# A change to a kernel

A Trainium2 kernel in Tile. Each change is traced through the code before it is run; then its result is given, and at the end why.

## The inputs

From the reference program:

~~~python
D_MODEL = 1024
BATCH = 1
SEQ = 256
DEPTH = 2
N_MIXERS = 2
N_POOL_GROUPS = 4
POOL_GROUP = D_MODEL // N_POOL_GROUPS
POOL_WINDOWS = (2, 4, 8, 16)
N_HEADS = 16
QK_NOPE = 64
QK_ROPE = 32
V_HEAD = 64
Q_LORA = D_MODEL // 4
KV_LORA = D_MODEL // 8
ROPE_THETA = 10000.0
D_FF = 11 * D_MODEL // 4
Q_BLOCK = 128
EPS = 1e-6
N_MOD = 9
N_POOL_LAYERS = (DEPTH + 1) // 2
N_MLA_LAYERS = DEPTH // 2
ATTN_SCALE = (QK_NOPE + QK_ROPE) ** -0.5
kernel_name = "hybrid_pool_mla_macaron_encoder"
_drawn_inputs = setup_inputs
def setup_inputs(seed: int = 0) -> dict:
    key = jax.random.key(seed)
    ks = jax.random.split(key, 20)
    n = jax.random.normal
    f32 = jnp.float32
    return {
        "x": n(ks[0], (BATCH, SEQ, D_MODEL), f32),
        "c": n(ks[1], (BATCH, D_MODEL), f32),
        "ada_w": n(ks[2], (DEPTH, D_MODEL, N_MOD * D_MODEL), f32) * (0.5 * D_MODEL ** -0.5),
        "ada_b": n(ks[3], (DEPTH, N_MOD * D_MODEL), f32) * 0.01,
        "norm_g": 1.0 + 0.05 * n(ks[4], (DEPTH, 6, D_MODEL), f32),
        "ffn_w_in": n(ks[5], (DEPTH, 2, D_MODEL, 2 * D_FF), f32) * D_MODEL ** -0.5,
        "ffn_w_out": n(ks[6], (DEPTH, 2, D_FF, D_MODEL), f32) * D_FF ** -0.5,
        "pool_w": n(ks[7], (N_POOL_LAYERS, N_POOL_GROUPS, POOL_GROUP, POOL_GROUP), f32) * POOL_GROUP ** -0.5,
        "pool_b": n(ks[8], (N_POOL_LAYERS, N_POOL_GROUPS, POOL_GROUP), f32) * 0.01,
        "pool_scale": 1.0 + 0.05 * n(ks[9], (N_POOL_LAYERS, D_MODEL), f32),
        "mla_w_in": n(ks[10], (N_MLA_LAYERS, D_MODEL, Q_LORA + KV_LORA + QK_ROPE), f32) * D_MODEL ** -0.5,
        "mla_q_norm": 1.0 + 0.05 * n(ks[11], (N_MLA_LAYERS, Q_LORA), f32),
        "mla_kv_norm": 1.0 + 0.05 * n(ks[12], (N_MLA_LAYERS, KV_LORA), f32),
        "mla_w_uq": n(ks[13], (N_MLA_LAYERS, Q_LORA, N_HEADS, QK_NOPE + QK_ROPE), f32) * Q_LORA ** -0.5,
        "mla_w_uk": n(ks[14], (N_MLA_LAYERS, KV_LORA, N_HEADS, QK_NOPE), f32) * KV_LORA ** -0.5,
        "mla_w_uv": n(ks[15], (N_MLA_LAYERS, KV_LORA, N_HEADS, V_HEAD), f32) * KV_LORA ** -0.5,
        "mla_w_o": n(ks[16], (N_MLA_LAYERS, N_HEADS * V_HEAD, D_MODEL), f32) * (N_HEADS * V_HEAD) ** -0.5,
    }
def setup_inputs(seed=0):
    import zlib
    import numpy as np
    out = dict(_drawn_inputs(seed))
    spreads = {}
    factors = {'pool_b': 4.215, 'mla_q_norm': 5.6}
    for name, (base, spread) in spreads.items():
        noise = np.random.default_rng([zlib.crc32(name.encode()), seed]).standard_normal(out[name].shape)
        drawn = base * np.exp(spread * noise) if base else spread * noise
        out[name] = __import__('jax').numpy.asarray(drawn.astype(out[name].dtype))
    for name, factor in factors.items():
        out[name] = (out[name] * factor).astype(out[name].dtype)
    return out
~~~

## The kernel

This version passes the check below. Parts that the changes do not touch are left out, as marked.

~~~python
import math
from contextlib import ExitStack
import numpy as np
import concourse.bass as bass
import concourse.tile as tile
from concourse import mybir
from concourse.masks import make_identity
from concourse._compat import with_exitstack
F32 = mybir.dt.float32
F32R = mybir.dt.float32r
AF = mybir.ActivationFunctionType
ALU = mybir.AluOpType
AX = mybir.AxisListType
P = 128
D = 1024
S = 256
NT = S // P
KD = D // P
DFF = 2816
CW = 256
NCH = DFF // CW
# ... lines 22 to 56 left out
):
    nc = tc.nc
    PSUM = bass.MemoryType.PSUM
    cpool = ctx.enter_context(tc.tile_pool(name="const", bufs=1))
    hlp = ctx.enter_context(tc.tile_pool(name="hl", bufs=N_HL))
    rawp = ctx.enter_context(tc.tile_pool(name="raw", bufs=N_RAW))
    rowp = ctx.enter_context(tc.tile_pool(name="row", bufs=2))
    smallp = ctx.enter_context(tc.tile_pool(name="small", bufs=2))
    statp = ctx.enter_context(tc.tile_pool(name="stat", bufs=4))
    psum = ctx.enter_context(tc.tile_pool(name="psum", bufs=2, space=PSUM))
# ... lines 67 to 69 left out
        return rawp.tile([P, 2048], F32, tag="raw", name=name)
    def tr_tile(name):
        return psum.tile([P, 512], F32, tag="tr", name=name)
    def acc_tile(t, name):
        return [psum.tile([P, 512], F32, tag=f"acc{t}{hf}", name=f"{name}_{hf}", bufs=1) for hf in range(2)]
    def hT_tile(t, part, name):
        return rowp.tile([P, KD, P], F32R, tag=f"hT{part}{t}", name=name, bufs=1)
# ... lines 77 to 79 left out
    def mm3(ps, lh, ll, rh, rl, first, last):
        nc.tensor.matmul(ps, lhsT=lh, rhs=rh, start=first, stop=False)
        nc.tensor.matmul(ps, lhsT=lh, rhs=rl, start=False, stop=False)
        nc.tensor.matmul(ps, lhsT=ll, rhs=rh, start=False, stop=last)
    def warm(n, tag, bufs):
        scratch = psum.tile([P, 512], F32, tag=tag, name="warm", bufs=bufs)
# ... lines 86 to 90 left out
    c_col = cpool.tile([P, KD], F32, name="c_col")
    nc.sync.dma_start(c_col, c_in.rearrange("o (p k) -> p (o k)", k=KD))
# ... lines 93 to 104 left out
    sc = cpool.tile([P, KD], F32, name="sc")
# ... lines 106 to 133 left out
    class Bulk:
        def __init__(self):
# ... lines 136 to 140 left out
            self.after = []
        def add(self, key, load, high, low):
            self.tasks.append((key, load, high, low))
# ... lines 144 to 176 left out
        def low_part(self, key, a, b, last, *rest):
            i = self.index(key)
            self.tasks[i][3](a, b, *rest)
            if last:
                assert i == self.done
                self.done += 1
                self.advance()
# ... lines 184 to 191 left out
        def finish_pe(self, n=99):
            self.after += [f() for f in self.fin[:n]]
            self.fin = self.fin[n:]
        def finish(self, n=99):
            self.finish_pe(n)
            for f in self.after:
                f()
            self.after = []
    bulk = Bulk()
    def split_work(name, st, put, width=2048):
        def high(lo_=0, hi_=width):
            if lo_ == 0:
                st.append(hl_tile(f"{name}H"))
            nc.scalar.copy(st[1][:, lo_:hi_], st[0][:, lo_:hi_])
        put_done = []
        def low(lo_=0, hi_=width, engine=nc.vector):
            if not put_done:
                st.append(hl_tile(f"{name}L"))
            raw, h, lo = st
            engine.tensor_sub(lo[:, lo_:hi_], raw[:, lo_:hi_], h[:, lo_:hi_].bitcast(F32))
            if not put_done:
                put_done.append(put(h, lo))
        return high, low
    mods = {}
    held = {}
    def ada_vector(layer, m, finish, hold=None, prefetch=None):
        st = {}
        wv = ada_w[layer].rearrange("(p k) n -> p k n", k=KD)
        def load(q):
            def go():
                if q == 1 and prefetch is not None:
                    prefetch()
                raw = raw_tile(f"ada{layer}{m}{q}")
                nc.sync.dma_start(
                    raw.rearrange("p (k n) -> p k n", k=2), wv[:, 2 * q : 2 * q + 2, m * D : (m + 1) * D]
                )
                st[q] = raw
            return go
        def compute(q):
            def go(j0=0, j1=2, n0=0, n1=D):
                rv = st[q].rearrange("p (k n) -> p k n", k=2)
                if q == 0 and j0 == 0:
                    st["acc"] = rowp.tile([P, D], F32, tag="acc", name=f"aacc{layer}{m}", bufs=3)
                acc = st["acc"]
                for j in range(j0, j1):
                    ada_step(acc[:, n0:n1], rv[:, j, n0:n1], 2 * q + j)
                if q == 3 and j1 == 2:
                    if hold is None:
                        bulk.fin += finish.parts(acc) if hasattr(finish, "parts") else [lambda: finish(acc)]
                    else:
                        held[hold] = lambda *args: finish(acc, *args)
            return go
        return [(("ada", layer, m, q), load(q), None, compute(q)) for q in range(4)]
    def ada_half(layer, m, hf, accs, pieces=(1, 1)):
        st = {}
        wv = ada_w[layer].rearrange("(p k) n -> p k n", k=KD)
        c0 = m * D + hf * 512
        def load(q):
            def go():
                raw = raw_tile(f"adah{m}{hf}{q}")
                rv = raw.rearrange("p (k n) -> p k n", k=4)
                for k in range(0, 4, 4 // pieces[q]):
                    ks = slice(k, k + 4 // pieces[q])
# ... lines 255 to 257 left out
        def compute(q):
            def go():
                rv = st.pop(q).rearrange("p (k n) -> p k n", k=4)
                if m not in accs:
                    accs[m] = rowp.tile([P, D], F32, tag="acc", name=f"aacc{layer}{m}", bufs=3)
# ... lines 263 to 265 left out
                if q == 1:
                    bulk.fin.append(lambda: finish_cols(layer, m, range(hf * 4, hf * 4 + 4))(acc))
# ... lines 268 to 273 left out
            nc.vector.scalar_tensor_tensor(acc, w, sc[:, k : k + 1], acc, op0=ALU.mult, op1=ALU.add)
    def finish_cols(layer, m, js=range(KD)):
        def go(acc, ps=None):
            ps = tr_tile(f"ps_mod{layer}{m}") if ps is None else ps
            j0, n = js[0], len(js)
            for j in js:
                nc.tensor.matmul(
                    ps[:, j : j + 1],
                    lhsT=acc[:, (j - j0) * P : (j - j0 + 1) * P],
                    rhs=ones[:, 0:1],
                    start=True,
                    stop=True,
                )
            if (layer, m) not in mods:
                mods[layer, m] = cpool.tile([P, KD], F32, name=f"mod{layer}{m}")
            col = mods[layer, m][:, j0 : j0 + n]
            b = C_B + layer * 72 + m * KD + j0
            def after():
                nc.vector.tensor_add(col, ps[:, j0 : j0 + n], cols[:, b : b + n])
                if m % 3 == 1:
                    g = (layer * 6 + 2 * (m // 3)) * KD + j0
                    nc.vector.scalar_tensor_tensor(col, col, 1.0, cols[:, g : g + n], op0=ALU.add, op1=ALU.mult)
            return after
        return go
    def finish_turned(layer, m):
        def parts(acc):
            def part(hf):
                ps = tr_tile(f"ps_turn{layer}{m}{hf}")
                for j in range(4):
                    c0 = (hf * 4 + j) * P
                    nc.tensor.transpose(ps[:, j * P : (j + 1) * P], acc[:, c0 : c0 + P], ident)
                if hf == 0:
                    mods[layer, m] = cpool.tile([P, KD], F32, name=f"mod{layer}{m}")
                col = mods[layer, m]
                def after():
                    nc.vector.reduce_sum(col[:, hf * 4 : hf * 4 + 4], ps.rearrange("p (j q) -> p j q", j=4), axis=AX.X)
                    if hf == 1:
                        b = C_B + layer * 72 + m * KD
                        nc.vector.tensor_add(col, col, cols[:, b : b + KD])
                        if m % 3 == 1:
                            g = (layer * 6 + 2 * (m // 3)) * KD
                            nc.vector.scalar_tensor_tensor(
                                col, col, 1.0, cols[:, g : g + KD], op0=ALU.add, op1=ALU.mult
                            )
                return after
            return [lambda: part(0), lambda: part(1)]
        def finish(acc):
            raise AssertionError
        finish.parts = parts
        return finish
    def shift_scale(layer, sub, held_ones=()):
# ... lines 325 to 334 stand in the diff
        def prefetch():
            for hf in range(2):
                for ap in (
                    ada_b[layer : layer + 1, m * D + hf * 512 : m * D + (hf + 1) * 512],
                    norm_g[layer, 2 * sub + 1 : 2 * sub + 2, hf * 512 : (hf + 1) * 512],
                ):
                    r = rowp.tile([P, 512], F32, tag="bc", name="bc", bufs=4)
                    nc.sync.dma_start(r, ap.to_broadcast([P, 512]))
                    rows.append(r)
        def half(acc, dst, hf, ps, halves=None, staged=None):
            sl = slice(hf * 512, (hf + 1) * 512)
            src = acc[:, hf * 512 : (hf + 1) * 512]
            if halves is None:
                nc.tensor.matmul(ps, lhsT=ones, rhs=src, start=True, stop=True)
            else:
                for i, part in enumerate(halves):
                    nc.tensor.matmul(ps, lhsT=ones_r, rhs=part, start=i == 0, stop=i == 1)
            if staged is not None:
                staged.append(lambda: nc.scalar.copy(dst[:, sl], ps))
            def after():
                nc.vector.tensor_add(dst[:, sl], ps if staged is None else dst[:, sl], rows[2 * hf])
                nc.vector.scalar_tensor_tensor(
                    dst[:, sl], dst[:, sl], 1.0, rows[2 * hf + 1], op0=ALU.add, op1=ALU.mult
                )
            return after
        def row_tile():
            mods[layer, m] = rowp.tile([P, D], F32, tag="G", name=f"G{layer}{sub}", bufs=1)
            return mods[layer, m]
        def finish(acc, banks, staged=None, turns=None):
            dst = row_tile()
            afters = [None, None]
            def sums(hf):
                afters[hf] = half(acc, dst, hf, banks[hf], staged=staged)
            if turns is None:
                sums(0)
                sums(1)
            else:
                turns += [lambda: sums(0), lambda: sums(1)]
            def after(halves):
                for hf in halves:
                    afters[hf]()
            return after
        def parts(acc):
            st = []
            def part(hf):
                if hf == 0:
                    st.append(row_tile())
                return half(acc, st[0], hf, tr_tile(f"ps_row{layer}{m}{hf}"), splits[hf])
            splits = [None, None]
            for hf in range(2) if in_parts else ():
                pair = [rowp.tile([P, 512], F32R, tag="hs", name=f"row{x}", bufs=4) for x in "HL"]
# ... lines 386 to 388 left out
        finish.parts = parts
        return ada_vector(layer, m, finish, hold, prefetch)
# ... lines 391 to 415 left out
    def post_add(t, y, norm, G, last=False):
        r, tmp, early = norm
        s2 = None if last else statp.tile([P, 2], F32, tag="ss", name="s2")
        for hf in range(2):
# ... lines 420 to 425 left out
            if last:
# ... lines 427 to 430 left out
    def post(t, y, weight, G, last=False):
        return post_add(t, y, post_norm(t, y, weight, G), G, last)
# ... lines 433 to 440 left out
    def turn_half(t, hf, xr, ps=None):
        ps = tr_tile(f"ps_h{t}{hf}") if ps is None else ps
# ... lines 443 to 446 left out
    def mod_half(t, hf, ps, hT, layer, sub, on_act, own=False):
# ... lines 448 to 476 left out
    def pre(t, xr, layer, sub, mid=nop, banks=(None, None)):
        hT = new_hT(t)
        h0, l0, _ = mod_half(t, 0, turn_half(t, 0, xr, banks[0]), hT, layer, sub, True)
        h1, l1, _ = mod_half(t, 1, turn_half(t, 1, xr, banks[1]), hT, layer, sub, False)
# ... lines 481 to 486 left out
    class FFN:
# ... lines 488 to 497 left out
        def task_in(self, c, q):
            st = []
            def load():
                raw = raw_tile(f"wi{c}{q}")
                self.load_in(raw, c, q)
                st.append(raw)
# ... lines 504 to 512 left out
        def task_out(self, c):
            wo = ffn_w_out[self.layer, self.fi].rearrange("(a p) d -> p a d", p=P)
            st = []
            def load():
                raw = raw_tile(f"wo{c}")
                nc.sync.dma_start(raw.rearrange("p (a d) -> p a d", a=2), wo[:, 2 * c : 2 * c + 2, :])
                st.append(raw)
# ... lines 520 to 522 left out
        def plan(self, ada, first_chunk=0, extra_out=None, last=NCH - 1):
            ada = list(ada)
            slots = list(range(max(2, first_chunk - 1), last))
            per = {c: len(ada) * (i + 1) // len(slots) - len(ada) * i // len(slots) for i, c in enumerate(slots)}
            seq = []
            take = lambda n: [ada.pop(0) for _ in range(min(n, len(ada)))]
            if extra_out is not None:
                seq += [self.task_out(extra_out)]
            for c in range(first_chunk, NCH):
                if c == 2:
                    seq += [self.task_out(1)]
                seq += [self.task_in(c, 0), self.task_in(c, 1)]
                n = per.get(c - 1, 0)
                seq += take(n // 2)
                if c > 0 and c != 2:
                    seq += [self.task_out(c - 1)]
                seq += take(n - n // 2)
            seq += take(len(ada)) + [self.task_out(NCH - 1)]
            for t in seq:
                bulk.add(*t)
# ... lines 543 to 550 left out
        def mm_in(self, ps, c, t, hT, ks):
            hh, hl = hT
            for k in ks:
                wh, wl = self.wi[c, k // 4]
                mm3(ps, hh[:, k, :], hl[:, k, :], wh[:, k % 4, :], wl[:, k % 4, :], k == 0, k == KD - 1)
# ... lines 556 to 561 left out
        def inn(self, c, t, hT, mid=nop):
            ps = psum.tile([P, 512], F32, tag="in", name=f"in{c}{t}")
            self.mm_in(ps, c, t, hT, range(4))
            mid()
            self.mm_in(ps, c, t, hT, range(4, KD))
# ... lines 567 to 576 left out
        def outt(self, c, t, mid=nop):
            if t not in self.acc:
                self.acc[t] = acc_tile(t, f"acc{t}")
            acc = self.acc[t]
            gh, gl = self.st.pop((c, t))
# ... lines 582 to 596 left out
        def head(self, hT0, chain1):
# ... lines 598 to 608 left out
            bulk.low_part(wo0, 0, 1024, False)
            next(c1)
            bulk.low_part(wo0, 1024, 2048, True)
# ... lines 612 to 627 left out
        def head_first(self, hT, h0, halves):
            pss = {}
            for c in range(3):
                if c > 0:
                    a = acc_tile(c - 1, f"first{c}")
                for t in range(NT):
                    pss[c, t] = psum.tile([P, 512], F32, tag="in", name=f"in0{t}") if c == 0 else a[t]
# ... lines 635 to 642 left out
            def rest(c, t):
                if c == 0:
                    hh, hl = hT[t]
                    wh, wl = self.wi[0, 1]
                    for lh, w in ((hh, wh), (hl, wh), (hh, wl)):
                        for k in range(4, KD):
                            nc.tensor.matmul(
                                pss[c, t], lhsT=lh[:, k, :], rhs=w[:, k % 4, :], start=False,
                                stop=lh is hh and w is wl and k == KD - 1,
                            )
                else:
                    self.mm_in(pss[c, t], c, t, hT[t], range(4, KD))
# ... lines 655 to 683 left out
        def unit(self, c, t, hT):
# ... lines 685 to 694 left out
            self.pend_out.append(self.pend_tr.pop(0))
            self.pend_tr.append((c, t))
            if len(self.pend_out) > 1:
                self.outt(*self.pend_out.pop(0))
            bulk.finish(min(summed, 1))
# ... lines 700 to 703 left out
        def tail(self, hT, post0, pre0, after, next_weights, nxt=None, between=nop, between2=(nop, nop), silu_done=nop):
# ... lines 705 to 708 left out
            while len(self.pend_out) > 1:
                self.outt(*self.pend_out.pop(0))
# ... lines 711 to 714 left out
            bulk.finish()
# ... lines 716 to 726 left out
            xr = after(s2)
# ... lines 728 to 738 left out
    def pool_task():
        st = []
        def load():
# ... lines 742 to 745 left out
            st.append(raw)
        def put(h, lo):
            pool_st["w"] = (h.rearrange("p (k n) -> p k n", k=KD), lo.rearrange("p (k n) -> p k n", k=KD))
# ... lines 749 to 756 left out
    def pool_map(t, hT):
# ... lines 758 to 761 left out
        for hf in range(2):
            ps = psum.tile([P, 512], F32, tag="in", name=f"z{t}{hf}")
# ... lines 764 to 771 left out
            copies.append((z[:, sl], ps))
        return copies
    def pool_bias(t):
        acc = acc_tile(t, f"accp{t}")
# ... lines 776 to 784 left out
    def pool_mix(acc, t, tt, groups=range(NG)):
# ... lines 786 to 793 left out
    def pool_scale_rows(t, acc, halves=(0, 1)):
# ... lines 795 to 801 left out
    mla = {}
    def mla_tasks():
        wv = mla_w_in.rearrange("(k p) n -> p k n", p=P)
        n_in = 4 * WIN_COLS
        def add(key, fill, width, put):
            st = []
            def load():
                raw = raw_tile(key)
                fill(raw)
                st.append(raw)
            bulk.add((key,), load, *split_work(key, st, put, width))
        for q in range(2):
            add(
# ... lines 815 to 819 left out
                lambda h, lo, q=q: mla.__setitem__(
# ... lines 821 to 830 left out
        add("mukv", fill_ukv, 2048, lambda h, lo: mla.__setitem__("ukv", (h, lo)))
        for q in range(2):
            add(
# ... lines 834 to 836 left out
                lambda h, lo, q=q: mla.__setitem__(("uq", q), (h, lo)),
            )
        wov = mla_w_o.rearrange("(j p) d -> p j d", p=P)
        for q in range(4):
            add(
# ... lines 842 to 846 left out
                lambda h, lo, q=q: mla.__setitem__(
# ... lines 848 to 850 left out
    def mla_consts():
        mla["ktab"] = cpool.tile([P, NT, 64], F32, name="ktabs")
        nc.sync.dma_start(mla["ktab"], ktab)
    def mla_query_consts():
        mla["qtab"] = [smallp.tile([P, S], F32, tag="sil", name=f"qtab{a}") for a in range(2)]
        for a in range(2):
            nc.sync.dma_start(mla["qtab"][a], qtab[:, a, :])
    def mla_latents(t, hT, mid=nop, low_last=False):
        hh, hl = hT
        ps = psum.tile([P, 512], F32, tag="in", name=f"lat{t}")
        for half in range(2):
            if half == 1:
                mid()
            wh, wl = mla["win", half]
# ... lines 865 to 882 left out
    def mla_latents_norm(t, ps, ss):
# ... lines 884 to 887 left out
        cn = rowp.tile([P, 512], F32, tag="hs", name=f"cn{t}", bufs=4)
        kr = statp.tile([P, 64], F32, tag="kr", name="kr", bufs=2)
        nc.vector.tensor_mul(kr, ps[:, QL + KVL : WIN_COLS], mla["ktab"][:, t, :])
        def scale():
            nc.vector.tensor_scalar(cn[:, :QL], ps[:, :QL], r[:, 0:1], None, op0=ALU.mult)
            nc.scalar.activation(cn[:, QL : QL + KVL], ps[:, QL : QL + KVL], AF.Copy, scale=r[:, 1:2])
            nc.vector.tensor_add(
                cn[:, QL + KVL : 512].rearrange("p (r n) -> p r n", r=4),
                kr[:, 0:32].unsqueeze(1).to_broadcast([P, 4, 32]),
                kr[:, 32:64].unsqueeze(1).to_broadcast([P, 4, 32]),
            )
        return cn, scale
    def mla_latT(t, cn):
        if t == 0:
            lats = [rowp.tile([P, D], F32R, tag="acc", name=f"latT{i}", bufs=3) for i in range(2)]
            mla["latT"] = lats
        lq, lk = mla["latT"]
        ts = slice(t * P, (t + 1) * P)
        cqh = lq[:, 0:512].rearrange("p (k q) -> p k q", k=2)
        cql = lq[:, 512:1024].rearrange("p (k q) -> p k q", k=2)
        ckh, ckl = lk[:, 0:256], lk[:, 256:512]
        krh, krl = lk[:, 512:768], lk[:, 768:1024]
        pt = tr_tile(f"ps_lat{t}")
        for j in (0, 1, 2, 3):
            nc.tensor.transpose(pt[:, j * P : (j + 1) * P], cn[:, j * P : (j + 1) * P], ident)
        cs = rowp.tile([P, 512], F32, tag="hs", name=f"cs{t}", bufs=4)
        nc.vector.tensor_mul(
            cs[:, : 3 * P].rearrange("p (j q) -> p j q", j=3),
            pt[:, : 3 * P].rearrange("p (j q) -> p j q", j=3),
            cols[:, C_Q : C_Q + 3].unsqueeze(2).to_broadcast([P, 3, P]),
        )
        split(ckh[:, ts], ckl[:, ts], cs[:, 2 * P : 3 * P])
        split(krh[:, ts], krl[:, ts], pt[:, 3 * P :])
        split(cqh[:, :, ts], cql[:, :, ts], cs[:, : 2 * P].rearrange("p (k q) -> p k q", k=2))
        mla.update(cq=(cqh, cql), ck=(ckh, ckl), kr=(krh, krl))
    def mla_values(t):
        ckh, ckl = mla["ck"]
        uh, ul = mla["ukv"]
        ts = slice(t * P, (t + 1) * P)
        v = rowp.tile([P, D], F32, tag=f"hTH{t}", name=f"v{t}", bufs=1)
        mla["v", t] = v
        copies = []
        pss = acc_tile(1, f"v{t}")
        for hf in range(2):
            sl = slice(hf * 512, (hf + 1) * 512)
            wsl = slice(1024 + hf * 512, 1024 + (hf + 1) * 512)
            ps = pss[hf]
            mm3(ps, ckh[:, ts], ckl[:, ts], uh[:, wsl], ul[:, wsl], True, True)
            put = nc.scalar.copy if hf == 0 else nc.vector.tensor_copy
            copies.append(lambda put=put, sl=sl, ps=ps: put(v[:, sl], ps))
        return copies
# ... lines 939 to 945 stand in the diff
        kt = [
            rowp.tile([P, KD, P], F32R, tag=f"hTL{s}", name=f"kT{s}", bufs=1)
            .rearrange("p j q -> p (j q)")
            .rearrange("p (h x n) -> p h x n", h=2, x=2)
            for s in range(2)
        ]
        def rotary_keys(s):
            for x, kr_x in enumerate(mla["kr"]):
                nc.vector.tensor_copy(kt[s][64:128, 0, x, :], kr_x[64:128, :].bitcast(F32))
                nc.scalar.copy(kt[s][0:64, 1, x, :], kr_x[0:64, :].bitcast(F32))
        oTh = hl_tile("oTH").rearrange("p (j q) -> p j q", j=KD)
        oTl = hl_tile("oTL").rearrange("p (j q) -> p j q", j=KD)
        mla["o"] = (oTh, oTl)
        accs = {}
        st = {}
        LATE = HEADS - 3
        def att(i, h):
            if i not in accs:
                accs[i] = acc_tile(i, f"att{i}")
            return accs[i][h % 2]
        def pe_k(h):
            pr = h // 2
            ps = tr_tile(f"ps_k{pr}")
            wsl = slice(pr * P, (pr + 1) * P)
            mm3(ps[:, :S], uh[:, wsl], ul[:, wsl], ckh, ckl, True, True)
            st["k", pr] = ps
        def k_high(h):
            pr, s = h // 2, (h // 2) % 2
            for o in range(2):
                b = slice(o * 64, o * 64 + 64)
                nc.scalar.copy(kt[s][b, o, 0, :], st["k", pr][b, :S])
        def k_low(h):
            pr, s = h // 2, (h // 2) % 2
            ps = st.pop(("k", pr))
            for o in range(2):
                b = slice(o * 64, o * 64 + 64)
                nc.vector.tensor_sub(kt[s][b, o, 1, :], ps[b, :S], kt[s][b, o, 0, :].bitcast(F32))
        def pe_q(h):
            ps = tr_tile(f"ps_q{h}")
            wsl = slice(h * P, (h + 1) * P)
            for k in range(2):
                wh, wl = mla["uq", k]
                mm3(ps[:, :S], wh[:, wsl], wl[:, wsl], cqh[:, k, :], cql[:, k, :], k == 0, k == 1)
            st["q", h] = ps
        def q_mod(h):
            qm = smallp.tile([P, S], F32, tag="g", name=f"qm{h}")
            nc.vector.tensor_mul(qm, st["q", h][:, :S], mla["qtab"][h % 2])
            st["q", h] = qm
        def q_high(h):
            qh = smallp.tile([P, S], F32R, tag="gH", name=f"qh{h}", bufs=3)
            nc.scalar.copy(qh, st["q", h])
            st["qh", h] = qh
        def q_low(h):
            ql = smallp.tile([P, S], F32R, tag="gL", name=f"ql{h}", bufs=3)
            nc.vector.tensor_sub(ql, st["q", h], st["qh", h].bitcast(F32))
            st["q", h] = (st.pop(("qh", h)), ql)
        def pe_s(h):
            s = (h // 2) % 2
            qh, ql = st.pop(("q", h))
            ps = psum.tile([P, 512], F32, tag="in", name=f"s{h}")
# ... lines 1006 to 1016 left out
        def s_exp(h):
            ps, nm = st.pop(("s", h)), st.pop(("nm", h))
# ... lines 1019 to 1022 left out
                    p[:, t * S : (t + 1) * S], ps[:, t * S : (t + 1) * S], AF.Exp, bias=nm[:, t : t + 1],
                    accum_out=sm[:, t : t + 1],
                )
            st["p", h] = (p, sm)
        def p_norm(h):
            p, sm = st["p", h]
            rs = statp.tile([P, 2], F32, tag="rs", name=f"rs{h}")
            nc.vector.reciprocal(rs, sm)
            nc.gpsimd.tensor_scalar(p[:, 0:S], p[:, 0:S], rs[:, 0:1], None, op0=ALU.mult)
            nc.vector.tensor_scalar(p[:, S : 2 * S], p[:, S : 2 * S], rs[:, 1:2], None, op0=ALU.mult)
            st["p", h] = p
        def pe_pt(h):
            p = st.pop(("p", h))
            ps = att(0, h) if h < LATE else tr_tile(f"pt{h}")
            pv = ps.rearrange("p (k q) -> p k q", k=2)
            for kk in range(2):
                for t in range(NT):
                    nc.tensor.transpose(
                        pv[:, kk, t * P : (t + 1) * P], p[:, t * S + kk * P : t * S + (kk + 1) * P], ident
                    )
            st["pt", h] = ps
        def pt_copy(h):
            if h % 2 == 0:
                st["pT", h // 2] = rowp.tile([P, 2, 2, S], F32, tag="xr", name=f"pT{h // 2}")
            nc.scalar.copy(st["pT", h // 2][:, h % 2], st.pop(("pt", h)).rearrange("p (k q) -> p k q", k=2))
        def pe_pv(h):
            pr = h // 2
            pT = st.pop(("pT", pr))
            ps = (att(1, pr) if h < LATE + 1 else psum.tile([P, 512], F32, tag="in", name=f"pv{h}"))[:, 0:S]
            for kk in range(2):
                for o in range(2):
                    nc.tensor.matmul(
                        ps[o * 64 : o * 64 + 64, :],
                        lhsT=mla["v", kk][:, pr * P + o * 64 : pr * P + o * 64 + 64],
                        rhs=pT[:, o, kk, :],
                        start=kk == 0,
                        stop=kk == 1,
                    )
            st["o", pr] = ps
        def o_high(h):
            nc.scalar.copy(oTh[:, h // 2, :], st["o", h // 2])
        def o_low(h):
            nc.vector.tensor_sub(oTl[:, h // 2, :], st.pop(("o", h // 2)), oTh[:, h // 2, :].bitcast(F32))
        def on(i, lag, f):
            if 0 <= i - lag < HEADS:
                f(i - lag)
        even = lambda f: (lambda h: f(h) if h % 2 == 0 else None)
        odd = lambda f: (lambda h: f(h) if h % 2 == 1 else None)
        rotary_keys(0)
        for i in range(HEADS + 7):
            on(i, 5, pt_copy)
            on(i, 6, odd(o_high))
# ... lines 1075 to 1080 stand in the diff
            on(i, 0, even(k_high))
            on(i, 0, q_mod)
            on(i, 4, pe_pt)
            if i == 0:
                rotary_keys(1)
            during_act(i)
            on(i, 5, odd(pe_pv))
            on(i, 2, s_exp)
            on(i, 6, odd(o_low))
            during(i)
            on(i, 0, q_high)
            on(i, 0, even(k_low))
    def mla_out(t, acc, js):
        oTh, oTl = mla["o"]
        ts = slice(t * P, (t + 1) * P)
        for j in js:
            wh, wl = mla["wo", j // 2]
            for lhs, rhs, f, l in (
                (oTh, wh, j == 0, False),
                (oTh, wl, False, False),
                (oTl, wh, False, j == KD - 1),
            ):
                for hf in range(2):
                    nc.tensor.matmul(
                        acc[hf],
                        lhsT=lhs[:, j, ts],
                        rhs=rhs[:, j % 2, hf * 512 : (hf + 1) * 512],
                        start=f,
                        stop=l,
                    )
    f0, f2, f3, f5 = FFN(0, 0), FFN(0, 1), FFN(1, 0), FFN(1, 1)
    accs = {}
    first = ada_half(0, 0, 0, accs) + ada_half(0, 1, 0, accs, (1, 2))
    with_load = lambda t, f: (t[0], lambda: (t[1](), f()), *t[2:])
    first[1] = with_load(first[1], lambda: load_x(0))
    first[2] = with_load(first[2], lambda: load_x(1))
    h01, h11 = ada_half(0, 0, 1, accs), ada_half(0, 1, 1, accs, (1, 2))
    first += [f0.task_in_whole(0, 0), h01[0], f0.task_in(1, 0), h01[1], *h11, f0.task_in_whole(2, 0)]
    ss1 = shift_scale(0, 1)
    first += [f0.task_in(0, 1), ss1[0], f0.task_in(1, 1), ss1[1], f0.task_in(2, 1), f0.task_out(0)]
    first += [ss1[2], f0.task_out(1), ss1[3], f0.task_in(3, 0), f0.task_in(3, 1)]
    for t_ in first:
        bulk.add(*t_)
    ss2 = shift_scale(0, 2, (6, 7))
    f0.plan(ss1[4:] + gate(0, 0, in_parts=False) + ss2[:4] + gate(0, 1, hold="pool") + ss2[4:6], first_chunk=4, extra_out=2)
    pool_task()
# ... lines 1127 to 1133 stand in the diff
        s2 = statp.tile([P, 2], F32, tag="ss", name="s2")
        for hf in range(2):
            sumsq_half(s2, xt[t][:, hf * 512 : (hf + 1) * 512], hf, 1.0 / 32.0)
        return s2
    def chain1_of(y, weight, G, layer, sub, ss=None):
        def gen():
            r = post_norm(1, y, weight, G, ss=ss)
            yield
            s2 = post_add(1, y, r, G)
            yield
            xr = pre_xr(1, s2)
            yield
            yield pre(1, xr, layer, sub, banks=acc_tile(1, "ps_h1"))
        return gen
    def ffn(f, hT0, chain1, layer, sub, nlayer, nsub, next_weights, nxt=None, silu_done=nop):
        hT1 = f.head(hT0, chain1)
        f.body(2, [hT0, hT1])
        return ffn_tail(f, [hT0, hT1], layer, sub, nlayer, nsub, next_weights, nxt, silu_done=silu_done)
    def ffn_tail(f, hT, layer, sub, nlayer, nsub, next_weights, nxt=None, between=nop, between2=(nop, nop), silu_done=nop):
        G = lambda: mods[layer, 3 * sub + 2]
        return f.tail(
            hT,
            lambda acc: post(0, acc, 0.5, G()),
            lambda xr: pre(0, xr, nlayer, nsub),
            lambda s2: pre_xr(0, s2),
            next_weights,
            nxt,
            between,
            between2,
            silu_done,
        )
    bulk.until(("adah", 0, 0, 1))
    turn_g()
    turn_b()
    bulk.finish_pe()
    s20 = first_rstd(0)
    xr0 = pre_xr(0, s20)
    bulk.until(("adah", 1, 0, 0))
    bulk.finish()
    s21 = first_rstd(1)
    xr1 = pre_xr(1, s21)
    hT = [new_hT(0), new_hT(1)]
    turned = [turn_half(0, 0, xr0)]
    warm(6, "acc11", 1)
    turned += [turn_half(1, 0, xr1, psum.tile([P, 512], F32, tag="acc10", name="ps_h10", bufs=1))]
    warm(4, "acc11", 1)
    bulk.until(("adah", 1, 0, 1))
    bulk.finish()
    parts = [mod_half(t, 0, ps, hT[t], 0, 0, t == 1) for t, ps in enumerate(turned)]
    def first_halves():
        bulk.until(("adah", 0, 1, 0))
# ... lines 1185 to 1191 left out
        bulk.finish()
# ... lines 1193 to 1197 left out
        bulk.finish()
# ... lines 1199 to 1216 left out
    def last_ada2():
        pool_consts()
        bulk.low_part(ada2, 1, 2, True, 512, D)
    hT0 = ffn_tail(
        f0, hT, 0, 0, 0, 1, to_pool,
        between=lambda: bulk.low_part(ada2, 0, 1, False),
        between2=(lambda: bulk.low_part(ada2, 1, 2, False, 0, 512), last_ada2),
# ... lines 1224 to 1230 left out
    rows_of_gate = held["pool"]([psum.tile([P, 512], F32, tag="in", name=f"ps_row{hf}") for hf in range(2)])
# ... lines 1232 to 1236 left out
    bulk.low_part(ada3, 0, 1, False)
    f2.high_in(0, 0)
    hT1 = pre(1, xr, 0, 1)
    accp1 = pool_bias(1)
    (dst0, src0), (dst1, src1) = pool_map(1, hT1)
    bulk.low_part(ada3, 1, 2, True)
    f2.high_in(0, 1)
    nc.scalar.copy(dst0, src0)
    nc.scalar.copy(dst1, src1)
    f2.need_in(0, 1)
    f2.high_in(1, 0)
    pool_mix(accp1, 1, 0, (0, 1))
    pool_mix(accp0, 0, 1)
    pool_mix(accp1, 1, 0, (2, 3))
    pool_mix(accp1, 1, 1)
    more = warm(0, "in", 2)
    after = [reduce_held(0, 6)]
    more(2)
    after += [reduce_held(0, 7)]
    more(6)
    y0 = pool_scale_rows(0, accp0)
    r = post_norm(0, y0, 1.0, mods[0, 5], (0,))
    s2 = post_add(0, y0, r, mods[0, 5])
    y1 = pool_scale_rows(1, accp1, (0,))
    xr = pre_xr(0, s2)
    pool_scale_rows(1, accp1, (1,))
    ss = post_sq(y1, 1.0)
    for f in after:
        f()
    hT0 = pre(0, xr, 0, 2)
    more(6)
    def next_f3():
        f3.need_in(0, 1)
    hT0 = ffn(f2, hT0, chain1_of(y1, 1.0, mods[0, 5], 0, 2, ss), 0, 2, 1, 0, next_f3, ("wi", 1, 0, 1, 0))
    def next_mla():
        bulk.until(("mwi1",))
        mla_consts()
    hT0 = ffn(f3, hT0, chain1_of(f2.acc[1], 0.5, mods[0, 8], 1, 0), 1, 0, 1, 1, next_mla, silu_done=lambda: preload(AF.Exp))
    acc1 = f3.acc[1]
    def wide(n, scratch):
        for _ in range(n):
            nc.tensor.matmul(scratch, lhsT=ident, rhs=xt[0][:, 0:512], start=True, stop=True)
    lat0 = mla_latents(0, hT0)
    mla_query_consts()
    r = post_norm(1, acc1, 0.5, mods[1, 2])
    bulk.high(("mukv",))
    s2 = post_add(1, acc1, r, mods[1, 2])
    bulk.low_part(("mukv",), 1024, 2048, False)
    bulk.high_part(("muq0",), 0, 1024)
    stage, turns = [], []
    rows_of_gate = held["mla"](acc_tile(0, "gate_rows"), stage, turns)
    turns[0]()
    xr = pre_scale(1, rstd(s2, 1.0), 1)
    ss0 = mla_latents_sq(lat0)
    bulk.low_part(("muq0",), 0, 512, False)
    hT1 = new_hT(1)
    h0, l0, _ = mod_half(1, 0, turn_half(1, 0, xr), hT1, 1, 1, False, True)
    h1, l1, _ = mod_half(1, 1, turn_half(1, 1, xr), hT1, 1, 1, True, True)
    turns[1]()
    wide(1, psum.tile([P, 512], F32, tag="in", name="wide"))
    cn0, scale0 = mla_latents_norm(0, lat0, ss0)
    h0()
    h1()
    l0()
    scale0()
# ... lines 1302 to 1307 stand in the diff
        f()
    v0 = mla_values(0)
    ss1 = mla_latents_sq(lat1)
    cn1, scale1 = mla_latents_norm(1, lat1, ss1)
# ... lines 1312 to 1338 stand in the diff
            out_acc[0] = acc_tile(0, "accm0")
            mla_out(0, out_acc[0], range(0, 4))
            bulk.until(("mwo2",))
            rows_of_gate([0])
        elif i == HEADS + 3:
            bulk.until(("mwo3",))
            rows_of_gate([1])
            f5.high_in(0, 0)
# ... lines 1347 to 1353 stand in the diff
    r = post_norm(0, acc0, 1.0, mods[1, 5])
    s2 = post_add(0, acc0, r, mods[1, 5])
    acc1 = acc_tile(1, "accm1")
    mla_out(1, acc1, range(0, 6))
    f5.high_in(0, 1)
    xr = pre_xr(0, s2)
    f5.need_in(0, 1)
    f5.high_in(1, 0)
    hT0 = pre(0, xr, 1, 2)
    mla_out(1, acc1, range(6, 8))
    hT1 = f5.head(hT0, chain1_of(acc1, 1.0, mods[1, 5], 1, 2))
    f5.body(2, [hT0, hT1])
    f5.tail([hT0, hT1], lambda acc: post(0, acc, 0.5, mods[1, 8], True), nop, nop, nop)
    post(1, f5.acc[1], 0.5, mods[1, 8], True)
def _shape_constants():
    f = np.float32
    t = np.arange(S)
    mix = np.zeros((S, NG, S), f)
    for g, w in enumerate((2, 4, 8, 16)):
        hi = np.clip(t + w // 2, 0, S)
        lo = np.clip(t - w // 2, 0, S)
        inside = (t[:, None] >= lo[None, :]) & (t[:, None] < hi[None, :])
        mix[:, g, :] = inside / (hi - lo)[None, :].astype(f) - np.eye(S, dtype=f)
    inv = (1.0 / (10000.0 ** (np.arange(0, 32, 2, dtype=f) / f(32)))).astype(f)
    ang = np.arange(S, dtype=f)[:, None] * inv[None, :]
    cos, sin = np.cos(ang).astype(f), np.sin(ang).astype(f)
    ktab = np.concatenate([cos, cos, -sin, sin], axis=1).reshape(NT, P, 64).transpose(1, 0, 2)
    rope = np.concatenate([cos, cos, -sin, sin], axis=1).T
    one = np.ones((64, S), f)
    scale = f(96.0**-0.5)
    qtab = np.stack([np.concatenate([one, rope]), np.concatenate([rope, one])], axis=1) * scale
    return (
        np.ascontiguousarray(mix.reshape(S, NG * S)),
        np.ascontiguousarray(qtab.astype(f)),
        np.ascontiguousarray(ktab),
    )
_INS = [
    "x", "c", "ada_w", "ada_b", "norm_g", "ffn_w_in", "ffn_w_out", "pool_w", "pool_b", "pool_scale",
    "mla_w_in", "mla_q_norm", "mla_kv_norm", "mla_w_uq", "mla_w_uk", "mla_w_uv", "mla_w_o",
    "mix", "qtab", "ktab",
]
def kernel(**inputs):
    import concourse.bacc as _bacc
    import concourse.tile as _tile
    from concourse.bass_utils import run_bass_kernel_spmd as _run
    host = {k: np.asarray(v) for k, v in inputs.items()}
    host["mix"], host["qtab"], host["ktab"] = _shape_constants()
    wi = host["mla_w_in"][0]
    host["mla_w_in"] = np.concatenate([wi, wi[:, 400:416], wi[:, 384:400]], axis=1)
    uq = host["mla_w_uq"][0]
    nope, rope = uq[:, :, :64], np.concatenate([uq[:, :, 64:], uq[:, :, 80:], uq[:, :, 64:80]], axis=2)
# ... lines 1405 to 1413 left out
    for name in _INS:
        a = np.ascontiguousarray(host[name])
        arrays[f"in_{name}_dram"] = a
        args.append(
            nc.dram_tensor(f"in_{name}_dram", a.shape, mybir.dt.from_np(a.dtype), kind="ExternalInput").ap()
        )
    args.append(nc.dram_tensor("out_0_dram", (1, S, D), F32, kind="ExternalOutput").ap())
# ... lines 1421 to 1424 left out
~~~

## The check

Each version is built for the chip and then run in the instruction-level simulator with its race detector on. The run must end, and the outputs must be finite and agree with the reference within bounds. A version can fail by a data race, a semaphore race, a deadlock, NaN or inf, wrong values, a read of memory that it has not written, or a refusal by the build. The simulator fills memory that was never written with NaN and refuses most reads of bytes that still belong to an earlier tile. Tile gives a tile its slot at its first write; tiles of one tag take their slots in the order in which the code first writes them, while other ready work may be reordered; a deadlock over slots is found when the kernel is built.

## Change 1, to the kernel above

~~~diff
--- before.py
+++ after.py
@@ -325,10 +325,11 @@
         pieces = []
         for m in (3 * sub, 3 * sub + 1):
             hold = m in held_ones
-            pieces += ada_vector(layer, m, (finish_cols if hold else finish_turned)(layer, m), (layer, m) if hold else None)
+            finish = lambda acc, ps, js=range(KD), m=m: finish_cols(layer, m, js)(acc[:, js[0] * P : (js[-1] + 1) * P], ps)
+            pieces += ada_vector(layer, m, finish if hold else finish_turned(layer, m), (layer, m) if hold else None)
         return pieces
-    def reduce_held(layer, m, *bank):
-        return held.pop((layer, m))(*bank)
+    def reduce_held(layer, m, ps=None, js=range(KD)):
+        return held[layer, m](ps, js)
     def gate(layer, sub, hold=None, in_parts=True):
         m = 3 * sub + 2
         rows = []
@@ -939,7 +940,7 @@
     def preload(func):
         t = statp.tile([P, 1], F32, tag="preload", name="preload")
         nc.scalar.activation(t, mhalf, func)
-    def mla_heads(during_act, during):
+    def mla_heads(during_pe, during_act, during):
         cqh, cql = mla["cq"]
         ckh, ckl = mla["ck"]
         uh, ul = mla["ukv"]
@@ -1075,6 +1076,7 @@
             on(i, 2, pe_s)
             on(i, 0, even(pe_k))
             on(i, 0, pe_q)
+            during_pe(i)
             on(i, 2, s_max)
             on(i, 1, q_low)
             on(i, 3, p_norm)
@@ -1127,7 +1129,7 @@
     for t_ in ss2[6:]:
         bulk.add(*t_)
     f2.plan(gate(0, 2) + shift_scale(1, 0) + shift_scale(1, 1))
-    f3.plan(gate(1, 0) + shift_scale(1, 2) + gate(1, 1, hold="mla"))
+    f3.plan(gate(1, 0) + shift_scale(1, 2, (6, 7)) + gate(1, 1, hold="mla"))
     mla_tasks()
     f5.plan(gate(1, 2), last=NCH - 3)
     def first_rstd(t):
@@ -1302,6 +1304,8 @@
     l1()
     bulk.high_part(("muq1",), 0, 1024)
     bulk.high_part(("muq0",), 1024, 2048)
+    bulk.low_part(("muq0",), 512, 1024, False)
+    bulk.low_part(("muq1",), 0, 512, False)
     lat1 = mla_latents(1, hT1, lambda: mla_latT(0, cn0), True)
     bulk.low_part(("mukv",), 0, 1024, True)
     for f in stage:
@@ -1312,27 +1316,33 @@
     for f in v0:
         f()
     scale1()
-    bulk.low_part(("muq1",), 0, 512, False)
+    bulk.low_part(("muq1",), 512, 1024, False)
     bulk.high_part(("muq1",), 1024, 2048)
-    wide(3, psum.tile([P, 512], F32, tag="in", name="wide"))
+    banks = acc_tile(0, "ps_mod1")
+    after = [reduce_held(1, 7, banks[0])]
+    wide(1, psum.tile([P, 512], F32, tag="in", name="wide"))
+    after[0]()
     mla_latT(1, cn1)
+    after = [reduce_held(1, 6, banks[1], range(0, 4))]
     out_acc = {}
+    def during_pe(i):
+        if i == 0:
+            after.append(reduce_held(1, 6, banks[1], range(4, KD)))
+        elif i == 2:
+            out_acc["v"] = mla_values(1)
     def during_act(i):
-        if 6 <= i < 14:
-            n, piece = divmod(i - 6, 4)
+        n, piece = (i - 6) // 4, (i - 6) % 4
+        if n in (0, 1):
             bulk.high_part((f"mwo{n}",), piece * 512, piece * 512 + 512)
     def during(i):
-        if i == 1:
-            out_acc["v"] = mla_values(1)
-        elif i == 2:
+        if i == 2:
+            for f in after:
+                f()
             for f in out_acc.pop("v"):
                 f()
-            bulk.low_part(("muq0",), 512, 1024, False)
-        elif i == 3:
-            bulk.low_part(("muq1",), 512, 1024, False)
         elif i in (4, 5):
             bulk.low_part((f"muq{i - 4}",), 1024, 2048, True)
-        elif 7 <= i < 15:
+        if 7 <= i < 15:
             m, last = divmod(i - 7, 4)
             bulk.low_part((f"mwo{m}",), last * 512, last * 512 + 512, last == 3, nc.gpsimd)
         elif i == HEADS + 2:
@@ -1347,7 +1357,7 @@
         elif i == HEADS + 5:
             mla_out(0, out_acc[0], range(4, 7))
             preload(AF.Silu)
-    mla_heads(during_act, during)
+    mla_heads(during_pe, during_act, during)
     acc0 = out_acc[0]
     mla_out(0, acc0, range(7, 8))
     f5.need_in(0, 0)
~~~

### Trace

1. The diff, hunk by hunk.
- `shift_scale` / `reduce_held`: a held finish becomes a lambda over `(acc, ps, js, m)`. `held` is no longer popped, and `reduce_held` takes `ps` and `js`.
- `mla_heads` gains `during_pe`, called after `pe_q`.
- `f3.plan`: `shift_scale(1, 2, (6, 7))`. The accumulators `aacc16` and `aacc17` (tag `acc`, 3 slots) now stay live past f3.
- Low parts of `muq0` 512:1024 and `muq1` 0:512 move ahead of `mla_latents(1)`. `muq1` 512:1024 moves to the old place of `muq1` 0:512.
- New `banks = acc_tile(0, "ps_mod1")` (tags `acc00`, `acc01`). Column sums of m=7 go to `banks[0]` and of m=6 to `banks[1]`, the latter in two pieces.
- `mla_values(1)` moves from `during(1)` to `during_pe(2)`. `during_act` and `during` are rewritten.

2. Closures. Does the lambda bind the right m? `m=m` is a default argument, and `layer` is fixed per call. `ada_vector` receives the lambda as its parameter `finish`, so `held[hold] = lambda *args: finish(acc, *args)` sees its own function. Rebinding the local `finish` in the loop does not reach it. `reduce_held(0, 6)` passes `(None, range(8))`, giving `acc[:, 0:1024]` and `ps=None`, so `go` takes `tr_tile`, as before. The unpopped keys (0,6), (0,7), (1,6), (1,7) are distinct. This closes.

3. Indices of the piecewise sum. For `js=range(4, 8)` the lambda slices `acc[:, 512:1024]`, and `go` has j0=4, n=4. At j=4 lhsT is slice columns 0:128, which is acc 512:640, and the target is `ps[:, 4:5]`. At j=7 it is acc 896:1024 into `ps[:, 7:8]`. For `range(0, 4)`, acc 0:512 goes to `ps[:, 0:4]`. `col = mods[layer, m][:, j0 : j0 + n]` and `cols[:, b : b + n]` with `m * KD + j0` match. The second call finds `(1, 6)` in `mods` and makes no second tile.

Do the later `start=True` matmuls in `banks[1]` harm columns 0:4? The Trainium skill's PSUM page says that `first_mm` clears bits over the bank and quadrants, not data. Every column is a single finished matmul, so nothing needs the bits. This closes.

4. Who reads `mods[1, 6]` and `mods[1, 7]` first? They belong to sub 2 and are consumed by `pre(0, xr, 1, 2)` after the heads. m=7 is written by `after[0]()` before `mla_latT(1, cn1)`. m=6 is written in `during(2)` by two closures: the first is in the list before the heads, the second is appended in `during_pe(0)`. The list is run once. m=7 has `m % 3 == 1` and gets its gain term; m=6 does not. This matches `finish_turned`.

5. Slots of tag `acc`, bufs=3. In f3 the order is `aacc12`, `aacc16`, `aacc17`, `aacc15`. `aacc15` needs `aacc12` released; gate(1,0) finishes in f3, eight tasks earlier, independently of the held ones. After f3, `aacc16`, `aacc17` and `aacc15` fill all three slots. Layer 0 held the same three kinds (m=6, 7, 5) through its own tail.

Next come the two `latT` tiles in `mla_latT(0, cn0)`. The first write is `split(ckh...)` into `latT1`, then `krh`, then `cqh` into `latT0`. `turns[0]` and `turns[1]` have already read `aacc15`, so `latT1` has a slot. `latT0` must wait until `aacc17` or `aacc16` is released.

6. Is that wait a cycle? `aacc17` is released by the eight matmuls of `reduce_held(1, 7, banks[0])`, later in the code. They write `acc00`, whose former tile `gate_rows_0` is released by the `stage` copies `nc.scalar.copy(dst[:, sl], ps)`. Those copies also stand after the `cq` split in the code. If every engine issued strictly in code order and `split` used ScalarE (its body is left out), ScalarE would stop at the split and PE at the bank: a loop.

However, only the first writes of one tag keep code order; other ready work may be reordered. The chain in data terms is: stage copies need the `turns` matmuls and `G`; m=7 matmuls need `acc00` and `ones`; then `aacc17` is free; then the `cq` split. No member reads `latT0`.

PE work between the split and the m=7 sums is the rest of `mla_latents(1)` and `mla_values(0)`. The latter reads `mla["ck"]` (`latT1`) and `ukv` columns from 1024, whose low part was made earlier. It writes `acc10`/`acc11` and `hTH0`, none of them behind `latT0`. The stage copies can therefore go first. There is no cycle, only a delay of `cq`, which `pe_q(0)` reads later.

7. Other tags along that chain. `hs` has 4 slots: `cn0`, `cs0`, `cn1`, `cs1`, so a `cs0` held by the delayed split does not block `cn1`. `pt` (tag `tr`) is read by the `cs` multiply and the `kr` split, both before the `cq` split, so `tr` is freed. `in` has 2 slots: the `wide` scratch has no reader, and `lat1` is freed by `mla_latents_norm` and `scale1`, which do not depend on `latT0`.

After `latT0` the next user of `acc` is gate(1,2) in f5. `aacc16` is fully read at `during_pe(0)`, long before. If the free pool instead gave slots oldest first, `latT1` would wait for m=6; those matmuls need only `acc01` and `aacc16`, again independent of `ck`.

8. Banks against the heads. `att0` is first written by `pe_pt(0)` at i=4 (`acc00`), then `acc01` at i=5. `banks[0]` is read before the heads and `banks[1]` in `during(2)`. `mla_values(1)` at i=2 takes `acc10`/`acc11` after the `v0` copies; its own copies are in `during(2)`, and `att(1, ..)` starts at i=6 with `pe_pv(1)`. `mla["v", 1]` is set by then. `out_acc["v"]` is set in `during_pe(2)` before the pop in the same trip.

9. Weight parts. `muq0` 512:1024 low needs high 0:1024, made by `high_part(("muq0",), 0, 1024)` above. `muq1` 0:512 has `high_part(("muq1",), 0, 1024)` just before. Together with 1024:2048 at i=4 and i=5, both low tiles are fully covered. `pe_q(4)` needs columns 512:640 at i=4, now available earlier; `pe_q(8)` needs 1024 at i=8.

Only `last=True` calls meet `assert i == self.done`; the order mukv, muq0, muq1 is unchanged. `muq1L` is first written earlier, but still after `muq1H` with no other `hl` tile between. `N_HL` is left out; if it is too small, the subtraction waits for `mla_latents(1)`, which does not read `muq1L`.

10. Loop edges. `during_act`: i=5 gives n=-1, i=6 gives (0,0), i=13 gives (1,3), i=14 gives n=2. Active trips are 6 to 13, as before. `during`: the split `if` chains have disjoint ranges, so i=2, 4, 5 skip the second chain and i=HEADS+2 falls through to it.

11. Weighing. All names, columns, banks and reads close. The riskiest new access is the first write of `latT0` in a full `acc` tag, resting on the m=7 sums and the `stage` copies that follow in code. It closes because `nc.scalar.copy(dst[:, sl], ps)` and the m=7 matmuls need nothing from `latT0`, so they remain ready. A slot deadlock at the build is the main remaining risk. The forecast is a pass.

Verdict before the run: it passes the check (chance of passing: 75 in 100).

### Result

The version deadlocked.

~~~text
DeadlockException: Deadlock detected!
Tile mwo1_5206 (needed by I-5207, InstDMACopy from kernel.py::844) is waiting for a slot of tag 'raw' of pool 'raw' (bufs=4); all of that tag's slots are held by mukv_4822, muq0_4877, muq1_4918, mwo0_4924.
Tile latT0_5178 (needed by I-5191, InstTensorCopy from kernel.py::78) is waiting for a slot of tag 'acc' of pool 'row' (bufs=3); all of that tag's slots are held by aacc16_4121, aacc17_4381, latT1_5179.
Tile ps_mod1_0_5237 (needed by I-5239, InstMatmult from kernel.py::280) is waiting for a slot of tag 'acc00' of pool 'psum' (bufs=1); all of that tag's slots are held by gate_rows_0_5103.
If the tiles on a line above must be live at the same time, raise bufs= for their tag or give some of them another tag.
  line 1431, in kernel: with _tile.TileContext(nc) as tc, tc.manual_schedule():
~~~

## Trying a fix

The message leaves `latT0_5178`, first written by the copy I-5191, without an `acc` slot: `aacc16_4121`, `aacc17_4381` and `latT1_5179` hold all 3. Holding m=6 and m=7 in `f3.plan` sets this off. `aacc17` is freed only by the sums into `ps_mod1_0_5237`, which wait for `gate_rows_0_5103`. Its reader, the `stage` copy on ScalarE, stands after `mla_latT(0, cn0)`; likely `split` copies on ScalarE too, so under `tc.manual_schedule()` it cannot overtake I-5191. Step 6 described this loop but dismissed it by reordering. The `raw` line for `mwo1_5206` likely follows, since the last `mukv` low part stands behind the split. A repair must read `aacc17` before `latT0` is written, through a bank independent of `stage`. A `tr` tile does so without a fourth `acc` slot in SBUF.

~~~diff
--- before.py
+++ after.py
@@ -1307,4 +1307,5 @@
     bulk.low_part(("muq0",), 512, 1024, False)
     bulk.low_part(("muq1",), 0, 512, False)
+    reduce_held(1, 7)()
     lat1 = mla_latents(1, hT1, lambda: mla_latT(0, cn0), True)
     bulk.low_part(("mukv",), 0, 1024, True)
@@ -1319,14 +1320,12 @@
     bulk.low_part(("muq1",), 512, 1024, False)
     bulk.high_part(("muq1",), 1024, 2048)
-    banks = acc_tile(0, "ps_mod1")
-    after = [reduce_held(1, 7, banks[0])]
     wide(1, psum.tile([P, 512], F32, tag="in", name="wide"))
-    after[0]()
     mla_latT(1, cn1)
-    after = [reduce_held(1, 6, banks[1], range(0, 4))]
+    ps_mod16 = psum.tile([P, 512], F32, tag="acc01", name="ps_mod16", bufs=1)
+    after = [reduce_held(1, 6, ps_mod16, range(0, 4))]
     out_acc = {}
     def during_pe(i):
         if i == 0:
-            after.append(reduce_held(1, 6, banks[1], range(4, KD)))
+            after.append(reduce_held(1, 6, ps_mod16, range(4, KD)))
         elif i == 2:
             out_acc["v"] = mla_values(1)
~~~

The m=7 sums now stand before `mla_latT(0, cn0)` and need one `tr` slot, freed by the two `mod_half` calls before `h0()`. They release `aacc17`, so `latT1` takes the slot of `aacc15` and `latT0` that of `aacc17`. `aacc16` stays until trip 0, when no new `acc` tile is due. The m=6 bank follows the `stage` copies. Remaining risks are left-out readers of `tr` and a fault in the early `muq1` low part hidden so far; a pass is likely. Chance of passing: 87 in 100.

The patched version passed the check.

The run confirms that the patched version builds and passes the check; it was not run on a chip. The patch cures the fault for the check and still holds m=6 and m=7. It gives up the m=7 sums' place beside `wide(1, ...)`, before `mla_latT(1, cn1)`. "A repair must read `aacc17`" is too narrow: releasing `aacc16` would also free a slot. Nor must the bank be independent of `stage`: the staged copies could instead be moved, with the sums, ahead of `mla_latT(0, cn0)`. That `split` copies on ScalarE, and the `raw` link, remain guesses.

## Why change 1 failed

A first write into a full tag needs a release that can run before it. Before the change, `finish_turned(1, 6)` and `finish_turned(1, 7)` went to `bulk.fin` in f3, so of the accumulators only the gate's was held past f3, and three slots were enough. The m=6 sums can stay late, since the pair then needs just two of the three slots.

On a chip. The build stops while the instructions are being ordered, so no program exists and nothing reaches a chip.

The trace in hindsight. Step 6 reached this very loop and then dropped it: "The stage copies can therefore go first. There is no cycle, only a delay of `cq`". It assumed that ready work would be moved past the stuck split, and tested only data dependences. The code shows need before release: `mla_latT(0, cn0)` runs as `mid` inside `mla_latents(1, ...)`, while `for f in stage:` and all three `reduce_held(1, ...)` calls come after it. The `tc.manual_schedule()` of the message speaks against counting on such a move. The engine of the split's copy is not printed, so whether one engine's order or the order of the whole program held the staged copy back is not shown.

Steps 7 and 11 rest on the same assumption: step 7 clears the other tags, and the m=6 sums in `acc01`, by data dependences alone. In the patched version those sums still follow the staged copy of that bank, but `latT0` no longer waits for them. Step 5 counted the slots correctly, and its comparison with layer 0 settles nothing, since no `latT` pair is claimed there while the sums are held.

To carry over. When a change keeps accumulators live longer in a tag with few slots, check that in code order enough of their last reads stand before the next first write of that tag. A releasing read placed after it, and needing a bank that is also freed only after it, should be counted as a deadlock unless the reordering is shown.
